# A change to a kernel

A Trainium2 kernel in raw Bass for eight cores. Each change is traced through the code before it is run; then its result is given, and at the end why.

## The inputs

From the reference program:

~~~python
D_MODEL = 2048
BATCH = 2
SEQ = 4096
DEPTH = 1
CONV_DIM = 1024
CONV_GROUPS = 8
CONV_WIDTH = 3
N_HEADS = 16
QK_NOPE_DIM = 128
QK_ROPE_DIM = 64
QK_HEAD_DIM = QK_NOPE_DIM + QK_ROPE_DIM
V_HEAD_DIM = 128
Q_LORA_RANK = 768
KV_LORA_RANK = 512
ROPE_THETA = 10000.0
Q_BLOCK = 128
D_FF = 5632
NORM_EPS = 1e-6
NEG_INF = -1e30
IN_SIZES = (CONV_DIM, CONV_DIM, CONV_DIM, Q_LORA_RANK, KV_LORA_RANK, QK_ROPE_DIM, 2 * D_MODEL)
IN_WIDTH = sum(IN_SIZES)
IN_SPLIT_IDX = tuple(int(i) for i in np.cumsum(IN_SIZES)[:-1])
kernel_name = "hybrid_gated_conv_mla_convffn_block"
def setup_inputs(seed: int = 0) -> dict:
    key = jax.random.key(seed)
    ks = jax.random.split(key, 20)
    def dense(k, fan_in, fan_out):
        return jax.random.normal(k, (DEPTH, fan_in, fan_out), jnp.float32) * fan_in ** -0.5
    def gain(k, n):
        return 1.0 + 0.02 * jax.random.normal(k, (DEPTH, n), jnp.float32)
    x = jax.random.normal(ks[0], (BATCH, SEQ, D_MODEL), jnp.float32)
    positions = jnp.broadcast_to(jnp.arange(SEQ, dtype=jnp.int32), (BATCH, SEQ))
    return {
        "x": x,
        "positions": positions,
        "ln1_g": gain(ks[1], D_MODEL),
        "w_in": dense(ks[2], D_MODEL, IN_WIDTH),
        "b_gate": 0.01 * jax.random.normal(ks[3], (DEPTH, 2 * D_MODEL), jnp.float32),
        "conv_w": jax.random.normal(ks[4], (DEPTH, CONV_WIDTH, CONV_DIM), jnp.float32) * CONV_WIDTH ** -0.5,
        "w_conv_out": dense(ks[5], CONV_DIM, D_MODEL),
        "q_a_g": gain(ks[6], Q_LORA_RANK),
        "w_q_b": dense(ks[7], Q_LORA_RANK, N_HEADS * QK_HEAD_DIM),
        "kv_a_g": gain(ks[8], KV_LORA_RANK),
        "w_kv_b": dense(ks[9], KV_LORA_RANK, N_HEADS * (QK_NOPE_DIM + V_HEAD_DIM)),
        "q_norm_g": gain(ks[10], QK_HEAD_DIM),
        "k_norm_g": gain(ks[11], QK_HEAD_DIM),
        "w_mla_out": dense(ks[12], N_HEADS * V_HEAD_DIM, D_MODEL),
        "w_o": dense(ks[13], D_MODEL, D_MODEL),
        "ln2_g": gain(ks[14], D_MODEL),
        "w_ffn_up": dense(ks[15], D_MODEL, 2 * D_FF),
        "ffn_conv_w": jax.random.normal(ks[16], (DEPTH, CONV_WIDTH, 2 * D_FF), jnp.float32) * CONV_WIDTH ** -0.5,
        "ffn_conv_b": 0.01 * jax.random.normal(ks[17], (DEPTH, 2 * D_FF), jnp.float32),
        "w_ffn_down": dense(ks[18], D_FF, D_MODEL),
    }
~~~

## The kernel

This version passes the check below. Parts that the changes do not touch are left out, as marked.

~~~python
import math
import numpy as np
import concourse.bass as bass
import concourse.mybir as mybir
from concourse.bass_utils import run_bass_kernel_spmd
F32 = mybir.dt.float32
BF16 = mybir.dt.bfloat16
I32 = mybir.dt.int32
U8 = mybir.dt.uint8
AF = mybir.ActivationFunctionType
ALU = mybir.AluOpType
D = 2048
NKEY = 4096
OWN = 1024
CH = 512
NS = 2
BQ = CH + 2
NQ = NS * BQ
NU = NQ + 4
NH = 16
DFF = 5632
EPS = 1e-6
QSCALE = 192.0 ** -0.5
# ... lines 24 to 35 stand in the diff
ARENA = 212480
A_CONST = 0
A_RING = 5888
NSLOT = 4
A_UOWN = A_RING + NSLOT * 4096
A_CT = A_UOWN + 16 * NU * 2
A_KROPE = A_CT + 32768
A_CSQ = A_KROPE + 8192
# ... lines 44 to 76 left out
    for kind, g, i in FFN_ORDER:
# ... lines 78 to 91 left out
        self.sem = nc.alloc_semaphore(name)
# ... lines 93 to 96 left out
    def up(self, *key, by=1):
        self.n += by
        assert key not in self.now, (self.name, key)
        self.now[key] = self.n
        return by
    def also(self, *key):
        self.now[key] = self.n
    def at(self, *key):
        return 1 if self.known is None else self.known[key]
QT = [(0, 344), (344, 342), (686, 342)]
UT = [(0, 344), (344, 344), (688, 344)]
GK = 512
NG = NKEY // GK
NSTG = 12
VS = 130
NPT = 6
LORD = [3, 7, 0, 1, 2, 4, 5, 6]
ACC = {"A": [0, VS, 2 * VS, 1024], "B": [512, 512 + VS, 512 + 2 * VS, 1024 + VS]}
STEPS = ([("X", pos, j) for pos in range(3) for j in range(4)]
# ... lines 116 to 133 left out
    return max(s for s, (kind, pos, j) in enumerate(STEPS) if kind in of and (len(kind) == 1 or j <= blk))
def step_cols(s):
    kind, pos, j = STEPS[s]
# ... lines 137 to 142 left out
def build_program(known=None):
    nc = bass.Bass("TRN2", target_bir_lowering=False)
    def din(name, shape, dt=F32):
        return nc.dram_tensor(name, list(shape), dt, kind="ExternalInput").ap()
    xk = din("xk", [NG * 128, 16 * GK])
    xo = din("xo", [NG * 128, 4 * CH])
    xh = din("xh", [128, 16 * 8])
    xres = din("xres", [16 * 128, NQ])
    posb = din("posb", [128, NKEY], I32)
    posh = din("posh", [128, 8], I32)
# ... lines 153 to 159 stand in the diff
    def V(off, shape, dt):
        sz = 2 if dt == BF16 else 4
        nb = int(np.prod(shape)) * sz
        assert off % 4 == 0 and off + nb <= ARENA, (off, nb)
        v = arena[:, off:off + nb].bitcast(dt)
        if len(shape) == 2:
            v = v.rearrange("p (a b) -> p a b", b=shape[1])
        if len(shape) == 3:
            v = v.rearrange("p (a b c) -> p a b c", b=shape[1], c=shape[2])
        return v
    def slots(ap, n):
        return ap.rearrange("p (s c) -> p s c", c=n)
    PS = [nc.alloc_psum_tensor("ps%d" % i, [128, 512], F32)[:, :] for i in range(4)]
# ... lines 173 to 175 left out
    PS += [nc.alloc_psum_tensor("ps7", [128, 512], F32)[:, :]]
    sigs = []
# ... lines 178 to 185 stand in the diff
    ld_xr = [sig("ld_xr%d" % c) for c in range(16)]
    st_out = [sig("st_out%d" % c) for c in range(16)]
    st_last = sig("st_last")
    p_lat, p_ql, p_sc, p_pv, p_prj, p_cv, p_gt, p_wo, p_ff = (
        sig("prod_" + n) for n in ("lat", "qlat", "scores", "pv", "proj", "conv", "gate", "wo", "ffn"))
    a_lat, a_ql, a_exp, a_prj, a_cv, a_gt, a_wo, a_ff = (
        sig("act_" + n) for n in ("lat", "qlat", "exp", "proj", "conv", "gate", "wo", "ffn"))
# ... lines 193 to 204 stand in the diff
    ident = msk[:, 128:256]
    maskh = msk[:, 256:256 + 4 * NHB]
    krss = V(a, [32], F32)
# ... lines 208 to 211 left out
    who = V(a + 644, [NTURN], I32)
    a += 644 + 4 * NTURN
    assert a <= A_RING, a
    def C(name, k=0, n=1, p=128):
        return cst[0:p, CO[name] + k:CO[name] + k + n]
# ... lines 217 to 229 left out
    cT = V(A_CT, [4, NKEY], BF16)
    kropeT = V(A_KROPE, [NKEY], BF16)
    CSq = V(A_CSQ, [NQ], F32)
    a = A_SCR
    xb = [V(a + i * 16384, [16, GK], BF16) for i in range(3)]
    a += 3 * 16384
    xob = V(a, [4, CH], F32)
    a += 8192
    wkv_sb = V(a, [16, 640], BF16)
    a += 20480
    tab = [V(a + i * 4 * GK, [GK], F32) for i in range(2)]
    a += 8 * GK
    ca, cb, cd = (4 * GK * i + a for i in range(3))
# ... lines 243 to 245 left out
    e1 = V(a, [GK], F32)
    vs = V(a + 2048, [GK], F32)
    kr = V(a + 4096, [GK], F32)
    kp = V(a + 6144, [GK], F32)
    sqkv = V(a + 8192, [4, GK], BF16)
# ... lines 251 to 253 left out
    sqh = V(a + 512, [16, 8], BF16)
    poshb = V(a + 768, [8], I32)
    tabh = V(a + 800, [8], F32)
    rxh = V(a + 832, [8], F32)
    cha, chb, chd = (a + 864 + 32 * i for i in range(3))
# ... lines 259 to 265 stand in the diff
    a += 6 * NQ * 4
    sqq = V(A_ATTW + 16384 + 128 * VS, [6, NQ], BF16)
# ... lines 268 to 283 left out
    PT = [V(a + i * 1024, [CH], BF16) for i in range(NPT)]
# ... lines 285 to 344 left out
    assert a <= ARENA, a
# ... lines 346 to 355 stand in the diff
        for k in range(16):
            st = {"start": k == 0, "stop": k == 15}
            if k % 4 == 0:
                e.wait_ge(ld_x[0][k // 4].sem, ld_x[0][k // 4].at(0))
            folded = d_lat if k % 2 else a_lat
            e.wait_ge(folded.sem, folded.at("fold", k))
            ins = e.matmul(PS[5], lhsT=wkv_sb[:, k, 512:640], rhs=xb[0][:, k, :], **st)
            if k == 15:
                ins.then_inc(p_lat.sem, p_lat.up("kr", 0))
            for m in range(4):
                ins = e.matmul(PS[1 + m], lhsT=wkv_sb[:, k, m * 128:(m + 1) * 128], rhs=xb[0][:, k, :], **st)
                if k == 15:
                    ins.then_inc(p_lat.sem, p_lat.up("kv", 0, m))
            if k % 4 == 3:
                q = k // 4
                e.wait_ge(a_lat.sem, a_lat.at("sq", 0, q))
                for kk in range(4):
                    ins = e.matmul(PS[0], lhsT=ones, rhs=sq[:, q, kk, :], start=k == 3 and kk == 0,
# ... lines 374 to 448 stand in the diff
                freed[p] = (a_ql, ("sqq", i, t))
                u += 1
                for k in range(16):
                    if i == 0 and k % 4 == 0:
                        e.wait_ge(d_lat.sem, d_lat.at("own", (k // 4 if t == 0 else 4 + k // 4), 3))
# ... lines 454 to 465 left out
            ins.then_inc(p_ql.sem, p_ql.up("ss", t))
# ... lines 467 to 527 left out
        kind, pos, j = STEPS[s]
# ... lines 529 to 533 left out
        kind, pos, j = STEPS[s]
# ... lines 535 to 538 left out
    turn = {}
    def pe_turns(e):
        e.wait_ge(ld_who.sem, ld_who.at(0))
        for pos in range(3):
            for i, (what, most) in enumerate((("q", 2 * BQ), ("far", 2048), ("near", 4 * VS))):
                turn[what, pos] = e.value_load(who[0:1, 3 * pos + i:3 * pos + i + 1]).with_bounds(
                    min_val=0, max_val=most, guaranteed_mod_val=0, out_of_modulus=4)
    def pe_scores(e, h, s):
        hb = h % 2
        kind, pos, j = STEPS[s]
# ... lines 549 to 560 left out
        freed[b] = (a_exp, ("s", h, s))
    def pe_pv(e, h, s):
        hb = h % 2
        kind, pos, j = STEPS[s]
# ... lines 565 to 599 left out
        freed[p] = (d_ev, ("hs", h))
# ... lines 601 to 612 left out
        freed[p] = (d_ev, ("ah", h))
# ... lines 614 to 621 left out
        freed[p] = (d_ev, ("a", h, x))
# ... lines 623 to 658 left out
        freed[p] = (d_cv if kind == "c" else a_cv, (kind, i, t))
# ... lines 660 to 726 left out
            e.wait_ge(a_wo.sem, a_wo.at("sq", c, t))
            ins = e.matmul(PS[p][:, 0:n], lhsT=ones, rhs=sq2[:, c % 3, off:off + n], start=c == 0, stop=c == 15)
        ins.then_inc(p_wo.sem, p_wo.up("ss", c))
# ... lines 730 to 764 left out
    def pe_ffn(e):
# ... lines 766 to 770 left out
        for kind, g, i in FFN_ORDER:
            if kind == "up":
                pe_up(e, g * 11 + i)
            elif g == 3 and i < 2:
                for half in range(2):
                    pe_down_part(e, g, i, half, 0, 10)
                if i == 1:
                    for c in range(2):
                        for half in range(2):
                            pe_down_part(e, g, c, half, 10, 11)
                        wback(("fd", g, c), p_ff)
            else:
# ... lines 783 to 799 stand in the diff
    def act_sines(e, c):
        e.wait_ge(d_lat.sem, d_lat.at("angle", c))
        if c >= 2:
            e.wait_ge(d_lat.sem, d_lat.at("csq" if c < 4 else "kp", c - 2))
        e.activation(out=tab[c % 2], in_=V(ca, [GK], F32), func=AF.Sin, scale=C("sgn")).then_inc(
# ... lines 805 to 817 stand in the diff
        return rx[ci] if ci < 2 else rx[2 + ci % 2]
# ... lines 819 to 824 stand in the diff
        e.wait_ge(a_lat.sem, a_lat.at("ln", ci))
        e.activation(out=r, in_=r, func=AF.Exp, scale=-0.5).then_inc(a_lat.sem, a_lat.up("rx", ci))
    def act_kv_square(e, ci, m):
# ... lines 828 to 872 stand in the diff
        for i in range(6):
# ... lines 874 to 881 left out
    def act_qlat_norm(e):
        for t in range(3):
            off, n = QT[t]
            e.wait_ge(p_ql.sem, p_ql.at("ss", t))
            e.activation(out=lnq[:, off:off + n], in_=PS[bank_of["qs", t]][:, 0:n], func=AF.Ln, scale=1.0 / 768,
                         bias=EPS).then_inc(a_ql.sem, a_ql.up("lnq", t))
# ... lines 888 to 939 left out
        kind, pos, j = STEPS[s]
# ... lines 941 to 995 left out
    def act_wo(e):
        e.wait_ge(d_gt.sem, d_gt.at("end"))
        e.wait_ge(p_gt.sem, p_gt.at("end"))
        for c in range(16):
            for t, (off, n) in enumerate(QT):
                e.wait_ge(d_wo.sem, d_wo.at("h", c, t))
                e.activation(out=u2[:, c, off:off + n], in_=hres[:, c, off:off + n], func=AF.Identity,
                             scale=C("g2", c)).then_inc(a_wo.sem, a_wo.up("u2", c, t))
                if c >= 3 and t == 0:
                    e.wait_ge(p_wo.sem, p_wo.at("ss", c - 3))
                e.activation(out=sq2[:, c % 3, off:off + n], in_=hres[:, c, off:off + n], func=AF.Square).then_inc(
                    a_wo.sem, a_wo.up("sq", c, t))
        e.wait_ge(p_wo.sem, p_wo.at("ss", 15))
        for t, (off, n) in enumerate(QT):
            p = (6, 7, 5)[t]
            e.activation(out=rstd2[:, off:off + n], in_=PS[p][:, 0:n], func=AF.Ln, scale=1.0 / D, bias=EPS).then_inc(
                a_wo.sem, a_wo.up("ln", t))
        for t, (off, n) in enumerate(QT):
            e.wait_ge(a_wo.sem, a_wo.at("ln", t))
            e.activation(out=rstd2[:, off:off + n], in_=rstd2[:, off:off + n], func=AF.Exp, scale=-0.5).then_inc(
# ... lines 1016 to 1021 stand in the diff
                e.wait_ge(d_ff.sem, d_ff.at(kind, j, 2))
                if j:
                    e.wait_ge(d_ff.sem, d_ff.at("f", j - 1))
                e.activation(out=y_, in_=slots(A_, BQ)[:, :, 2:BQ], func=AF.Identity, scale=C("fcw", 3 * jc + 2),
                             bias=C("fcb", jc)).then_inc(a_ff.sem, a_ff.up("y" + kind, j))
# ... lines 1027 to 1034 left out
    def dve_turns(e, c, n):
        pos, x, nf, ang, nin = angle_views(c, n)
        if c == -1:
            e.wait_ge(ld_posh.sem, ld_posh.at(0))
            pos = poshb
        else:
            e.wait_ge(ld_pos.sem, ld_pos.at(c))
        dve_step(e, e.tensor_copy(out=x, in_=pos), "posf", c)
        dve_step(e, e.tensor_scalar(out=ang, in0=x, scalar1=C("invf"), scalar2=None, op0=ALU.mult), "ang0", c)
        dve_step(e, e.scalar_tensor_tensor(out=ang, in0=x, scalar=C("invflo"), in1=ang, op0=ALU.mult, op1=ALU.add), "ang1", c)
        dve_step(e, e.tensor_scalar(out=nf, in0=ang, scalar1=INV2PI, scalar2=C("turn"), op0=ALU.mult, op1=ALU.add), "tq", c)
        dve_step(e, e.tensor_copy(out=nin, in_=nf), "ni", c)
        dve_step(e, e.tensor_copy(out=nf, in_=nin), "nf", c)
    def dve_reduce(e, c, n):
        pos, x, nf, ang, nin = angle_views(c, n)
        dve_step(e, e.scalar_tensor_tensor(out=x, in0=nf, scalar=-C1, in1=ang, op0=ALU.mult, op1=ALU.add), "r0", c)
        dve_step(e, e.scalar_tensor_tensor(out=x, in0=nf, scalar=-C2, in1=x, op0=ALU.mult, op1=ALU.add), "r1", c)
        dve_step(e, e.tensor_scalar(out=x, in0=x, scalar1=C("quarter"), scalar2=PI_LO, op0=ALU.add, op1=ALU.min), "r2", c)
        dve_step(e, e.tensor_scalar(out=x, in0=x, scalar1=-PI_LO, scalar2=None, op0=ALU.max), "angle", c)
    def dve_angles(e, c, n):
        dve_turns(e, c, n)
        dve_reduce(e, c, n)
    def dve_halo(e):
        e.wait_ge(a_lat.sem, a_lat.at("sin", -1))
        e.tensor_scalar(out=slots(CSq, BQ)[:, :, 0:2], in0=slots(tabh[:, 0:4], 2), scalar1=C("gq2"), scalar2=None,
                        op0=ALU.mult).then_inc(d_lat.sem, d_lat.up("csqh"))
        e.wait_ge(ld_xh.sem, ld_xh.at(0))
        e.wait_ge(a_lat.sem, a_lat.at("sqh"))
        dve_step(e, e.tensor_tensor(out=xhb, in0=xhb, in1=C("g1", 0, 16).unsqueeze(2).to_broadcast([128, 16, 8]),
                                    op=ALU.mult), "xhg")
        e.wait_ge(a_lat.sem, a_lat.at("rx", -1))
        for s in range(NS):
            e.tensor_tensor(out=u_own[:, :, BQ * s:BQ * s + 2], in0=xhb[:, :, 2 * s:2 * s + 2],
                            in1=rxh[:, 2 * s:2 * s + 2].unsqueeze(1).to_broadcast([128, 16, 2]), op=ALU.mult).then_inc(
                d_lat.sem, d_lat.up("uh", s))
        e.tensor_tensor(out=u_own[:, :, NQ:NU], in0=xhb[:, :, 4:8],
                        in1=rxh[:, 4:8].unsqueeze(1).to_broadcast([128, 16, 4]), op=ALU.mult).then_inc(
# ... lines 1072 to 1084 stand in the diff
            e.wait_ge(a_lat.sem, a_lat.at("sqkr", ci - 1))
        e.tensor_tensor(out=kr, in0=PS[5], in1=r, op=ALU.mult).then_inc(d_lat.sem, d_lat.up("kr", ci))
        e.wait_ge(d_lat.sem, d_lat.at("kr", ci))
        e.wait_ge(a_lat.sem, a_lat.at("sin", ci))
        if ci:
# ... lines 1090 to 1102 stand in the diff
        for k in range(4):
# ... lines 1104 to 1125 stand in the diff
        e.tensor_tensor(out=gqe, in0=C("gqn"), in1=C("gkn"), op=ALU.mult).then_inc(d_set.sem, d_set.up("gqe"))
        dve_fold(e, 1)
        dve_turns(e, 0, GK)
        dve_fold(e, 3)
# ... lines 1130 to 1140 stand in the diff
            off, n = QT[t]
            e.wait_ge(a_ql.sem, a_ql.at("rq", t))
            for i in range(6):
                e.scalar_tensor_tensor(out=qn[:, i, off:off + n], in0=qlatf[:, i, off:off + n], scalar=C("qag", i),
                                       in1=rstdq[:, off:off + n], op0=ALU.mult, op1=ALU.mult).then_inc(
# ... lines 1146 to 1361 left out
        for A_, y_, jc, nm, kind in ((Ag[ab], yg3, j, "yg", "g"), (Au[ab], yu3, 44 + j, "y", "u")):
# ... lines 1363 to 1365 left out
            e.scalar_tensor_tensor(out=y_, in0=A3[:, :, 1:BQ - 1], scalar=C("fcw", 3 * jc + 1), in1=y_, op0=ALU.mult,
                                   op1=ALU.add).then_inc(d_ff.sem, d_ff.up(nm + "1", j))
            e.wait_ge(d_ff.sem, d_ff.at(nm + "1", j))
            e.scalar_tensor_tensor(out=y_, in0=A3[:, :, 0:BQ - 2], scalar=C("fcw", 3 * jc), in1=y_, op0=ALU.mult,
                                   op1=ALU.add).then_inc(d_ff.sem, d_ff.up(nm, j))
# ... lines 1371 to 1375 left out
    def dve_down(e, g, c):
        h3 = slots(hres[:, c, :], BQ)
        for half in range(2):
# ... lines 1379 to 1384 left out
            if g == 3:
                out = obuf[c % 2][:, 512 * half:512 * half + 512]
                if c >= 2:
                    e.wait_ge(st_out[c - 2].sem, st_out[c - 2].at(0))
# ... lines 1389 to 1394 stand in the diff
                dve_up(e, g * 11 + i)
            else:
                dve_down(e, g, i)
    def pool_weights(e, b):
# ... lines 1399 to 1403 left out
        e.dma_start(out=ring[:, s, 0:k * n], in_=wall[WOFF[b]:WOFF[b + 1]].rearrange("(p f) -> p f", p=128)).then_inc(
            ld_w[s].sem, ld_w[s].up(b, by=16))
    def pool_mask(e, h, s):
        own = PT[s % NPT][:, 0:128]
        e.wait_ge(a_exp.sem, a_exp.at("s", h, s))
        e.tensor_tensor(out=own, in0=own, in1=maskd, op=ALU.mult).then_inc(m_msk.sem, m_msk.up("d", h, s))
# ... lines 1410 to 1432 stand in the diff
        e.wait_ge(ld_msk.sem, ld_msk.at(0))
# ... lines 1434 to 1440 left out
                pool_weights(e, head + 2 * h)
                pool_weights(e, head + 2 * h + 1)
# ... lines 1443 to 1469 stand in the diff
        for c in range(16):
            e.dma_start(out=hres[:, c, :], in_=xres[c * 128:(c + 1) * 128, :]).then_inc(
                ld_xr[c].sem, ld_xr[c].up(0, by=16))
# ... lines 1473 to 1477 left out
        e.dma_start(out=outT[15 * 128:, 0:512], in_=obuf[1][:, 0:512]).then_inc(st_out[15].sem, st_out[15].up(0, by=16))
        e.wait_ge(d_ff.sem, d_ff.at("h", 3, 15, 1))
        e.dma_start(out=outT[15 * 128:, 512:1024], in_=obuf[1][:, 512:1024]).then_inc(st_last.sem, st_last.up(0, by=16))
        for c in range(16):
# ... lines 1482 to 1489 stand in the diff
        pe_gates(e)
# ... lines 1491 to 1531 left out
def prepare_inputs(x, positions, ln1_g, w_in, b_gate, conv_w, w_conv_out, q_a_g, w_q_b, kv_a_g, w_kv_b,
# ... lines 1533 to 1535 left out
    positions = np.asarray(positions)
# ... lines 1537 to 1551 stand in the diff
           "w_o": np.asarray(w_o, f32)[0], "w_up": np.asarray(w_ffn_up, f32)[0], "w_dn": np.asarray(w_ffn_down, f32)[0]}
    wall = np.empty((WTOTAL,), f32)
    for i, (key, f, r0, k, c0, n) in enumerate(WBLOCKS):
        wall[WOFF[i]:WOFF[i + 1]].reshape(128, k, n)[...] = \
            fam[f][r0:r0 + k * 128, c0:c0 + n].reshape(k, 128, n).transpose(1, 0, 2)
    cst = np.zeros((128, NC_CONST), f32)
    def put(name, arr):
        arr = np.asarray(arr, f32)
        cst[0:arr.shape[0], CO[name]:CO[name] + arr.shape[1]] = arr
# ... lines 1561 to 1563 left out
    put("convw", np.stack([_chunked(cw[k], 8) for k in range(3)], axis=2).reshape(128, 24))
    put("qag", _chunked(np.asarray(q_a_g, f32)[0], 6))
    put("kvag", _chunked(np.asarray(kv_a_g, f32)[0], 4))
# ... lines 1567 to 1575 stand in the diff
    put("fcb", _chunked(np.asarray(ffn_conv_b, f32)[0], 88))
    inv64 = 10000.0 ** (-np.arange(0, 64, 2, dtype=np.float64) / 64.0)
    inv_freq = inv64.astype(f32)
# ... lines 1579 to 1588 stand in the diff
        b, j = divmod(c, 4)
        own, groups = _chunks(j), _groups(j)
        korder = np.concatenate([np.arange(CH) + CH * groups[pos] for pos in LORD])
        halo = np.concatenate([CH * g + d + np.arange(2) for d in (-2, -4) for g in own])
        qorder = np.concatenate([CH * g + np.arange(-2, CH) for g in own])
        xb = np.concatenate([np.zeros((4, D), f32), x[b]], axis=0)
# ... lines 1595 to 1605 left out
        msk = np.zeros((128, NMSK), f32)
# ... lines 1607 to 1633 left out
~~~

## The check

Each version is built for the chip and then run in the instruction-level simulator with its race detector on. The run must end, and the outputs must be finite and agree with the reference within bounds. A version can fail by a data race, a semaphore race, a deadlock, NaN or inf, wrong values, a read of memory that it has not written, or a refusal by the build. The simulator fills memory that was never written with NaN and refuses most reads of bytes that still belong to an earlier tile.

## Change 1, to the kernel above

~~~diff
--- before.py
+++ after.py
@@ -24,12 +24,13 @@
 _c = {}
 _o = 0
 for _n, _w in [("g1", 16), ("bgate", 32), ("convw", 24), ("qag", 6), ("kvag", 4), ("gqn", 1), ("gq2", 1),
-               ("gkn", 1), ("gk2", 1), ("g2", 16), ("fcw", 264), ("fcb", 88),
-               ("invf", 1), ("invflo", 1), ("sgn", 1), ("turn", 1), ("quarter", 1), ("fold", 128)]:
+               ("gkn", 1), ("gk2", 1), ("g2", 16),
+               ("invf", 1), ("invflo", 1), ("sgn", 1), ("turn", 1), ("quarter", 1), ("fold", 128), ("fcw", 264), ("fcb", 88)]:
     _c[_n] = _o
     _o += _w
 CO = _c
 NC_CONST = _o
+NC_FIRST = CO["fcw"]
 NHB = 28
 NMSK = 128 + 128 + 4 * NHB
 NTURN = 9
@@ -153,7 +154,7 @@
     whod = din("who", [1, NTURN], I32)
     cstd = din("cst", [128, NC_CONST])
     mskd = din("msk", [128, NMSK])
-    wkvin = din("wkvin", [128, 16 * 640])
+    wkvin = din("wkvin", [128, 16 * 576])
     wall = din("wall", [WTOTAL])
     outT = nc.dram_tensor("outT", [D, OWN], F32, kind="ExternalOutput").ap()
     arena = nc.alloc_sbuf_tensor("arena", [128, ARENA], U8)
@@ -178,8 +179,8 @@
     def sig(name):
         sigs.append(Sig(nc, name, known))
         return sigs[-1]
-    ld_cst, ld_msk, ld_xh, ld_posh, ld_pos, ld_xo, ld_who = (
-        sig("ld_" + n) for n in ("cst", "msk", "xh", "posh", "pos", "xo", "who"))
+    ld_cst, ld_fcw, ld_msk, ld_xh, ld_posh, ld_pos, ld_xo, ld_who = (
+        sig("ld_" + n) for n in ("cst", "fcw", "msk", "xh", "posh", "pos", "xo", "who"))
     ld_x = [[sig("ld_x%d%d" % (b, q)) for q in range(4)] for b in range(3)]
     ld_wkv = [sig("ld_wkv%d" % i) for i in range(NSTG)]
     ld_w = [sig("ld_w%d" % s) for s in range(NSLOT)]
@@ -193,12 +194,14 @@
     d_set, d_lat, d_ql, d_prj, d_ev, d_cv, d_gt, d_wo, d_ff = (
         sig("dve_" + n) for n in ("setup", "lat", "qlat", "proj", "evac", "conv", "gate", "wo", "ffn"))
     m_msk = sig("masks")
+    m_ss = sig("token_squares")
     a = A_CONST
     cst = V(a, [NC_CONST], F32)
     a += NC_CONST * 4
     ones = V(a, [128], BF16)
     halfs = V(a + 256, [128], BF16)
-    a += 512
+    onesf = V(a + 512, [128], F32)
+    a += 1024
     msk = V(a, [NMSK], BF16)
     a += NMSK * 2
     maskd = msk[:, 0:128]
@@ -259,7 +262,8 @@
     a += 960
     assert a <= ARENA, a
     sq = ring.rearrange("p s (k n) -> p s k n", n=GK)
-    stage = [V(A_CT + 2560 * i, [640], F32) for i in range(NSTG)]
+    sums = V(A_CT, [4, NKEY // 2], F32)[:, :, 5 * GK // 2:7 * GK // 2]
+    stage = [V(A_CT + 2304 * i, [576], F32) for i in range(NSTG)]
     qn = V(A_SCR, [6, NQ], BF16)
     a = A_SCR + 6 * NQ * 2
     qlatf = V(a, [6, NQ], F32)
@@ -346,10 +350,10 @@
     yg3, yu3 = slots(yg, CH), slots(yu, CH)
     bank_of = {}
     def pe_halo(e):
-        e.wait_ge(d_set.sem, d_set.at("ones"))
         e.wait_ge(a_lat.sem, a_lat.at("sqh"))
+        e.wait_ge(d_lat.sem, d_lat.at("vs", 0))
         for k in range(16):
-            ins = e.matmul(PS[6][:, 0:8], lhsT=ones, rhs=sqh[:, k, :], start=k == 0, stop=k == 15)
+            ins = e.matmul(PS[7][:, 0:8], lhsT=ones, rhs=sqh[:, k, :], start=k == 0, stop=k == 15)
         ins.then_inc(p_lat.sem, p_lat.up("ssh"))
     def pe_first(e):
         e.wait_ge(d_set.sem, d_set.at("ones"))
@@ -374,75 +378,102 @@
                                    stop=k == 15 and kk == 3)
         ins.then_inc(p_lat.sem, p_lat.up("ss", 0))
         p_lat.also("xq", 0, 3)
-    def pe_squares(e, ci, half):
-        if half == 0:
-            e.wait_ge(d_lat.sem, d_lat.at("e1", ci - 1))
-        for k in range(8 * half, 8 * half + 8):
+    def pe_squares(e, ci, q):
+        if q == 0:
+            e.wait_ge(d_lat.sem, d_lat.at("krope", ci - 1))
+        e.wait_ge(a_lat.sem, a_lat.at("sq", ci, q))
+        for k in range(4):
+            ins = e.matmul(PS[0], lhsT=ones, rhs=sq[:, q, k, :], start=q == 0 and k == 0, stop=q == 3 and k == 3)
+        ins.then_inc(p_lat.sem, p_lat.up("ss" if q == 3 else "sq", ci, *(() if q == 3 else (q,))))
+    def pe_square_sum(e, ci):
+        e.wait_ge(d_lat.sem, d_lat.at("krope", ci - 1))
+        e.wait_ge(m_ss.sem, m_ss.at("sum", ci))
+        e.matmul(PS[0], lhsT=onesf, rhs=sums[:, 0, :], start=True, stop=True).then_inc(p_lat.sem, p_lat.up("ss", ci))
+    def pe_rope(e, ci, q0=0, q1=4):
+        if q0 == 0:
+            e.wait_ge(d_lat.sem, d_lat.at("krss", ci - 1))
+        for k in range(4 * q0, 4 * q1):
             if k % 4 == 0:
-                e.wait_ge(a_lat.sem, a_lat.at("sq", ci, k // 4))
-            ins = e.matmul(PS[0], lhsT=ones, rhs=sq[:, k // 4, k % 4, :], start=k == 0, stop=k == 15)
-        if half:
-            ins.then_inc(p_lat.sem, p_lat.up("ss", ci))
-    def pe_rope(e, ci):
-        e.wait_ge(d_lat.sem, d_lat.at("krss", ci - 1))
-        for k in range(16):
+                e.wait_ge(ld_x[ci % 3][k // 4].sem, ld_x[ci % 3][k // 4].at(ci))
             ins = e.matmul(PS[5], lhsT=wkv_sb[:, k, 512:640], rhs=xb[ci % 3][:, k, :], start=k == 0, stop=k == 15)
-        ins.then_inc(p_lat.sem, p_lat.up("kr", ci))
+        if q1 == 4:
+            ins.then_inc(p_lat.sem, p_lat.up("kr", ci))
     def pe_rope_sums(e, ci):
-        if ci:
-            e.wait_ge(d_lat.sem, d_lat.at("krope", ci - 1))
-        else:
-            e.wait_ge(a_lat.sem, a_lat.at("ln", -1))
+        e.wait_ge(d_lat.sem, d_lat.at("e1", ci))
         e.wait_ge(d_lat.sem, d_lat.at("kp", ci))
-        e.matmul(PS[6], lhsT=C("fold", 0, 128), rhs=kp, start=True, stop=True).then_inc(p_lat.sem, p_lat.up("kf", ci))
+        e.matmul(PS[0], lhsT=C("fold", 0, 128), rhs=kp, start=True, stop=True).then_inc(p_lat.sem, p_lat.up("kf", ci))
         e.wait_ge(a_lat.sem, a_lat.at("sqkr", ci))
         for bb in range(4):
             ins = e.matmul(PS[5][:, bb:bb + 1], lhsT=sqkr[:, bb * 128:(bb + 1) * 128], rhs=halfs[:, 0:1], start=True,
                            stop=True)
         ins.then_inc(p_lat.sem, p_lat.up("krss", ci))
-    def pe_group(e, ci):
-        for m in range(4):
-            if ci:
-                e.wait_ge(d_lat.sem, d_lat.at("c", ci - 1, m))
-                for k in range(16):
-                    ins = e.matmul(PS[1 + m], lhsT=wkv_sb[:, k, m * 128:(m + 1) * 128], rhs=xb[ci % 3][:, k, :],
-                                   start=k == 0, stop=k == 15)
-                    if m == 3 and k in (3, 7, 11):
-                        ins.then_inc(p_lat.sem, p_lat.up("xq", ci, k // 4))
-                ins.then_inc(p_lat.sem, p_lat.up("kv", ci, m))
-                if m == 3:
-                    p_lat.also("xq", ci, 3)
-            if m == 1 and ci:
-                pe_rope_sums(e, ci)
+    def kv_bank(ci, m):
+        return (1, 2, 3, 4, 6)[(4 * ci + m) % 5]
+    def pe_kv(e, ci, m, q0=0, q1=4):
+        if q0 == 0 and (ci, m) != (1, 0):
+            e.wait_ge(d_lat.sem, d_lat.at("c", *divmod(4 * ci + m - 5, 4)))
+        for k in range(4 * q0, 4 * q1):
+            if k % 4 == 0 and m == 0:
+                e.wait_ge(ld_x[ci % 3][k // 4].sem, ld_x[ci % 3][k // 4].at(ci))
+            ins = e.matmul(PS[kv_bank(ci, m)], lhsT=wkv_sb[:, k, m * 128:(m + 1) * 128], rhs=xb[ci % 3][:, k, :],
+                           start=k == 0, stop=k == 15)
+            if m == 3 and k in (3, 7, 11):
+                ins.then_inc(p_lat.sem, p_lat.up("xq", ci, k // 4))
+        if q1 == 4:
+            ins.then_inc(p_lat.sem, p_lat.up("kv", ci, m))
+            if m == 3:
+                p_lat.also("xq", ci, 3)
+    def pe_kv_sums(e, ci):
         if ci:
-            if ci + 1 < NG:
-                pe_squares(e, ci + 1, 0)
             e.wait_ge(d_lat.sem, d_lat.at("vs", ci - 1))
+        if ci == 1:
+            e.wait_ge(a_lat.sem, a_lat.at("ln", -1))
         for m in range(4):
             e.wait_ge(a_lat.sem, a_lat.at("sqkv", ci, m))
             ins = e.matmul(PS[7], lhsT=ones, rhs=sqkv[:, m, :], start=m == 0, stop=m == 3)
         ins.then_inc(p_lat.sem, p_lat.up("kvss", ci))
-        if ci == 0:
-            pe_rope_sums(e, ci)
-            pe_squares(e, ci + 1, 0)
+    def pe_second(e):
+        pe_kv_sums(e, 0)
+        for m in range(4):
+            pe_kv(e, 1, m, 0, 2)
+        pe_rope_sums(e, 0)
+        pe_kv(e, 1, 0, 2, 4)
+        pe_rope(e, 1)
+        for q in range(4):
+            pe_squares(e, 1, q)
+        pe_halo(e)
+        for m in range(1, 4):
+            pe_kv(e, 1, m, 2, 4)
+        pe_rope_sums(e, 1)
+        pe_kv_sums(e, 1)
+        pe_rope(e, 2)
+        for q in range(4):
+            pe_squares(e, 2, q)
+    def pe_group(e, ci):
+        for m in range(4):
+            pe_kv(e, ci, m)
+            if m == 2:
+                pe_rope_sums(e, ci)
         if ci + 1 < NG:
-            pe_squares(e, ci + 1, 1)
+            pe_square_sum(e, ci + 1)
+        pe_kv_sums(e, ci)
+        if ci + 1 < NG:
             pe_rope(e, ci + 1)
     def pe_latents(e):
         pe_first(e)
-        pe_halo(e)
-        for ci in range(NG):
+        pe_second(e)
+        for ci in range(2, NG):
             pe_group(e, ci)
         p_lat.also("end")
-    freed = {0: (d_lat, ("e1", NG - 1)), 5: (d_lat, ("krss", NG - 1)), 6: (d_lat, ("krope", NG - 1)),
-             7: (d_lat, ("vs", NG - 1)), **{1 + m: (d_lat, ("c", NG - 1, m)) for m in range(4)}}
+    freed = {0: (d_lat, ("krope", NG - 1)), 5: (d_lat, ("krss", NG - 1)), 7: (d_lat, ("vs", NG - 1)),
+             **{kv_bank(*divmod(i, 4)): (d_lat, ("c", *divmod(i, 4))) for i in range(4 * NG - 5, 4 * NG)}}
     def pe_qlat(e):
         u = 0
         for i in range(6):
             wv = wblock(e, ("qlat", i))
             for t in range(3):
                 off, n = QT[t]
-                p = (0, 5, 6, 7, 1, 2, 3, 4)[u % 8]
+                p = (3, 5, 0, 7, 4, 6, 1, 2)[u % 8]
                 s, key = freed[p]
                 e.wait_ge(s.sem, s.at(*key))
                 bank_of["ql", i, t] = p
@@ -783,17 +814,16 @@
                 for half in range(2):
                     pe_down_part(e, g, i, half, 0, 11)
                 wback(("fd", g, i), p_ff)
-    def act_halo(e):
+    def act_halo_square(e):
         e.wait_ge(ld_xh.sem, ld_xh.at(0))
         e.activation(out=sqh, in_=xhb, func=AF.Square).then_inc(a_lat.sem, a_lat.up("sqh"))
-        e.wait_ge(ld_cst.sem, ld_cst.at(0))
+    def act_halo_sine(e):
         e.wait_ge(d_lat.sem, d_lat.at("angle", -1))
         e.activation(out=tabh, in_=V(cha, [8], F32), func=AF.Sin, scale=C("sgn")).then_inc(
             a_lat.sem, a_lat.up("sin", -1))
-        act_sines(e, 0)
-        act_rms(e, 0)
+    def act_halo_rms(e):
         e.wait_ge(p_lat.sem, p_lat.at("ssh"))
-        e.activation(out=rxh, in_=PS[6][:, 0:8], func=AF.Ln, scale=1.0 / D, bias=EPS).then_inc(
+        e.activation(out=rxh, in_=PS[7][:, 0:8], func=AF.Ln, scale=1.0 / D, bias=EPS).then_inc(
             a_lat.sem, a_lat.up("ln", -1))
         e.wait_ge(a_lat.sem, a_lat.at("ln", -1))
         e.activation(out=rxh, in_=rxh, func=AF.Exp, scale=-0.5).then_inc(a_lat.sem, a_lat.up("rx", -1))
@@ -805,13 +835,17 @@
             a_lat.sem, a_lat.up("sin", c))
     def act_fold(e, k):
         e.wait_ge(ld_wkv[k % NSTG].sem, ld_wkv[k % NSTG].at(k))
-        e.activation(out=wkv_sb[:, k, :], in_=stage[k % NSTG], func=AF.Identity, scale=C("g1", k)).then_inc(
-            a_lat.sem, a_lat.up("fold", k))
+        e.activation(out=wkv_sb[:, k, 0:512], in_=stage[k % NSTG][:, 0:512], func=AF.Identity, scale=C("g1", k)).then_inc(
+            a_lat.sem, a_lat.up("fold0", k))
+        e.activation(out=slots(wkv_sb[:, k, 512:640], 64), in_=stage[k % NSTG][:, 512:576].unsqueeze(1).to_broadcast(
+            [128, 2, 64]), func=AF.Identity, scale=C("g1", k)).then_inc(a_lat.sem, a_lat.up("fold", k))
     def act_square(e, ci, q):
         b = ci % 3
         e.wait_ge(ld_x[b][q].sem, ld_x[b][q].at(ci))
-        if ci and q == 0:
-            e.wait_ge(p_lat.sem, p_lat.at("ss", ci - 1))
+        if 1 <= ci <= 3:
+            e.wait_ge(p_lat.sem, p_lat.at("ss", ci - 1) if q == 3 or ci == 1 else p_lat.at("sq", ci - 1, q))
+        if ci > 3:
+            e.wait_ge(m_ss.sem, m_ss.at("q", ci - 1, q))
         e.activation(out=sq[:, q], in_=xb[b][:, 4 * q:4 * q + 4, :], func=AF.Square).then_inc(
             a_lat.sem, a_lat.up("sq", ci, q))
     def rx_of(ci):
@@ -819,6 +853,8 @@
     def act_rms(e, ci):
         e.wait_ge(p_lat.sem, p_lat.at("ss", ci))
         r = rx_of(ci)
+        if ci == 0:
+            e.wait_ge(d_lat.sem, d_lat.at("e1", 0))
         if ci >= 4:
             e.wait_ge(d_lat.sem, d_lat.at("kr", ci - 2))
         e.activation(out=r, in_=PS[0], func=AF.Ln, scale=1.0 / D, bias=EPS).then_inc(a_lat.sem, a_lat.up("ln", ci))
@@ -828,45 +864,71 @@
         e.wait_ge(p_lat.sem, p_lat.at("kv", ci, m))
         if ci and m == 0:
             e.wait_ge(p_lat.sem, p_lat.at("kvss", ci - 1))
-        e.activation(out=sqkv[:, m, :], in_=PS[1 + m], func=AF.Square).then_inc(a_lat.sem, a_lat.up("sqkv", ci, m))
-    def act_group(e, ci):
+        e.activation(out=sqkv[:, m, :], in_=PS[kv_bank(ci, m)], func=AF.Square).then_inc(a_lat.sem, a_lat.up("sqkv", ci, m))
+    def act_key_square(e, ci):
         e.wait_ge(d_lat.sem, d_lat.at("kr", ci))
         if ci:
             e.wait_ge(p_lat.sem, p_lat.at("krss", ci - 1))
         e.activation(out=sqkr, in_=kr, func=AF.Square).then_inc(a_lat.sem, a_lat.up("sqkr", ci))
-        if ci == 0:
-            for m in range(4):
-                act_kv_square(e, 0, m)
-            for q in range(4):
-                act_square(e, 1, q)
-        else:
-            if ci + 1 < NG:
-                act_square(e, ci + 1, 0)
-                act_square(e, ci + 1, 1)
-            act_kv_square(e, ci, 0)
-            if ci + 1 < NG:
-                act_square(e, ci + 1, 2)
-            act_kv_square(e, ci, 1)
-            if ci + 1 < NG:
-                act_square(e, ci + 1, 3)
-            act_kv_square(e, ci, 2)
-            act_kv_square(e, ci, 3)
-        if ci + 1 < NG:
-            act_sines(e, ci + 1)
+    def act_kv_norm(e, ci):
         e.wait_ge(d_lat.sem, d_lat.at("vs", ci))
         e.activation(out=vs, in_=vs, func=AF.Ln, scale=1.0 / 512).then_inc(a_lat.sem, a_lat.up("lnkv", ci))
         e.wait_ge(a_lat.sem, a_lat.at("lnkv", ci))
         e.activation(out=vs, in_=vs, func=AF.Exp, scale=-0.5).then_inc(a_lat.sem, a_lat.up("rkv", ci))
+    def act_first_groups(e):
+        for m in range(4):
+            act_kv_square(e, 0, m)
+        act_kv_norm(e, 0)
+        act_rms(e, 0)
+        act_square(e, 1, 0)
+        act_key_square(e, 0)
+        for q in range(1, 4):
+            act_square(e, 1, q)
+        act_halo_square(e)
+        act_sines(e, 1)
+        act_rms(e, 1)
+        act_halo_rms(e)
+        act_key_square(e, 1)
+        act_square(e, 2, 0)
+        act_kv_square(e, 1, 0)
+        act_square(e, 2, 1)
+        act_kv_square(e, 1, 1)
+        act_kv_square(e, 1, 2)
+        act_kv_square(e, 1, 3)
+        act_square(e, 2, 2)
+        act_kv_norm(e, 1)
+        act_square(e, 2, 3)
+        act_rms(e, 2)
+        act_square(e, 3, 0)
+        act_square(e, 3, 1)
+        act_sines(e, 2)
+        act_key_square(e, 2)
+        act_square(e, 3, 2)
+    def act_group(e, ci):
+        if ci + 1 < NG:
+            act_square(e, ci + 1, 3)
+        if ci > 2:
+            act_key_square(e, ci)
+        for m in range(4):
+            act_kv_square(e, ci, m)
+            if m and ci + 2 < NG:
+                act_square(e, ci + 2, m - 1)
+        act_kv_norm(e, ci)
         if ci + 1 < NG:
             act_rms(e, ci + 1)
+            act_sines(e, ci + 1)
+        if ci == 3:
+            act_halo_sine(e)
     def act_latents(e):
         e.wait_ge(ld_cst.sem, ld_cst.at(0))
         for q in range(4):
             act_fold(e, 4 * q)
             act_square(e, 0, q)
             act_fold(e, 4 * q + 2)
-        act_halo(e)
-        for ci in range(NG):
+            if q == 1:
+                act_sines(e, 0)
+        act_first_groups(e)
+        for ci in range(2, NG):
             act_group(e, ci)
         a_lat.also("end")
     def act_qlat(e):
@@ -1016,6 +1078,7 @@
                 a_wo.sem, a_wo.up("r2", t))
         a_wo.also("end")
     def act_ffn(e):
+        e.wait_ge(ld_fcw.sem, ld_fcw.at(0))
         for j in range(44):
             ab = j % 2
             for A_, y_, jc, kind in ((Ag[ab], yg3, j, "g"), (Au[ab], yu3, 44 + j, "u")):
@@ -1072,13 +1135,12 @@
             d_lat.sem, d_lat.up("uh", NS))
     def dve_fold(e, k):
         e.wait_ge(ld_wkv[k % NSTG].sem, ld_wkv[k % NSTG].at(k))
-        e.tensor_scalar(out=wkv_sb[:, k, :], in0=stage[k % NSTG], scalar1=C("g1", k), scalar2=None, op0=ALU.mult).then_inc(
-            d_lat.sem, d_lat.up("fold", k))
-    def dve_group(e, ci):
-        r = rx_of(ci)
-        ts = tab[ci % 2]
-        pos = LORD[ci]
-        cols = slice(pos * GK, (pos + 1) * GK)
+        e.tensor_scalar(out=wkv_sb[:, k, 0:512], in0=stage[k % NSTG][:, 0:512], scalar1=C("g1", k), scalar2=None,
+                        op0=ALU.mult).then_inc(d_lat.sem, d_lat.up("fold0", k))
+        e.tensor_scalar(out=slots(wkv_sb[:, k, 512:640], 64), in0=stage[k % NSTG][:, 512:576].unsqueeze(1).to_broadcast(
+            [128, 2, 64]), scalar1=C("g1", k), scalar2=None, op0=ALU.mult).then_inc(d_lat.sem, d_lat.up("fold", k))
+    def dve_key(e, ci):
+        r, ts = rx_of(ci), tab[ci % 2]
         e.wait_ge(a_lat.sem, a_lat.at("rx", ci))
         e.wait_ge(p_lat.sem, p_lat.at("kr", ci))
         if ci:
@@ -1090,13 +1152,17 @@
             e.wait_ge(p_lat.sem, p_lat.at("kf", ci - 1))
         e.scalar_tensor_tensor(out=kp, in0=kr, scalar=C("gk2"), in1=ts, op0=ALU.mult, op1=ALU.mult).then_inc(
             d_lat.sem, d_lat.up("kp", ci))
+    def dve_mean(e, ci):
+        e.wait_ge(p_lat.sem, p_lat.at("ss", ci))
         if ci:
+            e.wait_ge(a_lat.sem, a_lat.at("ln", ci))
             e.wait_ge(d_lat.sem, d_lat.at("vs", ci - 1))
         e.tensor_scalar(out=e1, in0=PS[0], scalar1=512 * EPS / D, scalar2=512 * EPS * EPS, op0=ALU.mult,
                         op1=ALU.add).then_inc(d_lat.sem, d_lat.up("e1", ci))
-        if ci < 2:
-            e.tensor_scalar(out=CSq[:, ci * BQ + 2:(ci + 1) * BQ], in0=ts, scalar1=C("gq2"), scalar2=None,
-                            op0=ALU.mult).then_inc(d_lat.sem, d_lat.up("csq", ci))
+    def dve_query_table(e, ci):
+        e.tensor_scalar(out=CSq[:, ci * BQ + 2:(ci + 1) * BQ], in0=tab[ci % 2], scalar1=C("gq2"), scalar2=None,
+                        op0=ALU.mult).then_inc(d_lat.sem, d_lat.up("csq", ci))
+    def dve_own(e, ci):
         own = slice(BQ * (ci // 4) + 2, BQ * (ci // 4) + BQ)
         e.wait_ge(ld_xo.sem, ld_xo.at(ci))
         e.wait_ge(a_lat.sem, a_lat.at("rx", ci // 4))
@@ -1104,22 +1170,61 @@
             kk = 4 * (ci % 4) + k
             e.scalar_tensor_tensor(out=u_own[:, kk, own], in0=xob[:, k, :], scalar=C("g1", kk), in1=rx[ci // 4],
                                    op0=ALU.mult, op1=ALU.mult).then_inc(d_lat.sem, d_lat.up("own", ci, k))
+    def dve_key_out(e, ci):
+        pos = LORD[ci]
         e.wait_ge(p_lat.sem, p_lat.at("kf", ci))
-        e.tensor_copy(out=kropeT[:, cols], in_=PS[6]).then_inc(d_lat.sem, d_lat.up("krope", ci))
+        e.tensor_copy(out=kropeT[:, pos * GK:(pos + 1) * GK], in_=PS[0]).then_inc(d_lat.sem, d_lat.up("krope", ci))
         e.wait_ge(p_lat.sem, p_lat.at("krss", ci))
         e.tensor_copy(out=krss[:, 4 * pos:4 * pos + 4], in_=PS[5][:, 0:4]).then_inc(d_lat.sem, d_lat.up("krss", ci))
-        if ci + 1 < NG:
-            dve_angles(e, ci + 1, GK)
+    def dve_kv_sum(e, ci):
         e.wait_ge(p_lat.sem, p_lat.at("kvss", ci))
         if ci:
             e.wait_ge(d_lat.sem, d_lat.at("c", ci - 1, 3))
         e.wait_ge(d_lat.sem, d_lat.at("e1", ci))
         e.tensor_tensor(out=vs, in0=PS[7], in1=e1, op=ALU.add).then_inc(d_lat.sem, d_lat.up("vs", ci))
+    def dve_kv(e, ci):
+        cols = slice(LORD[ci] * GK, (LORD[ci] + 1) * GK)
         e.wait_ge(a_lat.sem, a_lat.at("rkv", ci))
+        if ci == NG - 2:
+            e.wait_ge(p_lat.sem, p_lat.at("ss", NG - 1))
         for m in range(4):
-            e.scalar_tensor_tensor(out=cT[:, m, cols], in0=PS[1 + m], scalar=C("kvag", m), in1=vs,
+            e.scalar_tensor_tensor(out=cT[:, m, cols], in0=PS[kv_bank(ci, m)], scalar=C("kvag", m), in1=vs,
                                    op0=ALU.mult, op1=ALU.mult).then_inc(d_lat.sem, d_lat.up("c", ci, m))
+    def dve_first_groups(e):
+        dve_mean(e, 0)
+        dve_kv_sum(e, 0)
+        dve_kv(e, 0)
+        dve_key(e, 0)
+        dve_key_out(e, 0)
+        dve_angles(e, 1, GK)
+        dve_query_table(e, 0)
+        dve_mean(e, 1)
+        dve_key(e, 1)
+        dve_query_table(e, 1)
+        dve_key_out(e, 1)
+        dve_kv_sum(e, 1)
+        dve_kv(e, 1)
+        dve_angles(e, 2, GK)
+    def dve_group(e, ci):
+        dve_mean(e, ci)
+        dve_key(e, ci)
+        dve_own(e, (0, 1, 3, 5, 6, 7)[ci - 2])
+        dve_key_out(e, ci)
+        if ci + 1 < NG:
+            dve_turns(e, ci + 1, GK)
+        dve_kv_sum(e, ci)
+        if ci + 1 < NG:
+            dve_reduce(e, ci + 1, GK)
+        dve_kv(e, ci)
+        if ci == 2:
+            dve_angles(e, -1, 8)
+        if ci == 3:
+            dve_own(e, 2)
+        if ci == 4:
+            dve_own(e, 4)
+            dve_halo(e)
     def dve_latents(e):
+        e.memset(onesf, 1.0)
         e.memset(ones, 1.0)
         e.memset(halfs, 0.5).then_inc(d_set.sem, d_set.up("ones"))
         e.wait_ge(ld_cst.sem, ld_cst.at(0))
@@ -1130,11 +1235,9 @@
         dve_reduce(e, 0, GK)
         for k in range(5, 16, 2):
             dve_fold(e, k)
-        dve_angles(e, -1, 8)
-        for ci in range(NG):
+        dve_first_groups(e)
+        for ci in range(2, NG):
             dve_group(e, ci)
-            if ci == 0:
-                dve_halo(e)
         d_lat.also("end")
     def dve_qlat(e):
         for t in range(3):
@@ -1389,6 +1492,7 @@
             e.tensor_tensor(out=out, in0=PS[p], in1=hv, op=ALU.add).then_inc(
                 d_ff.sem, d_ff.up("h", g, c, half))
     def dve_ffn(e):
+        e.wait_ge(ld_fcw.sem, ld_fcw.at(0))
         e.wait_ge(p_wo.sem, p_wo.at("ss", 15))
         for kind, g, i in FFN_ORDER:
             if kind == "up":
@@ -1410,23 +1514,48 @@
     def pool_halo_mask(e, h):
         e.wait_ge(a_exp.sem, a_exp.at("h", h))
         e.tensor_tensor(out=PH, in0=PH, in1=maskh, op=ALU.mult).then_inc(m_msk.sem, m_msk.up("h", h))
+    def pool_square_add(e, ci, q):
+        if q == 1 and ci == 3:
+            e.wait_ge(d_lat.sem, d_lat.at("fold", 15))
+            e.wait_ge(a_lat.sem, a_lat.at("fold", 14))
+        elif q == 1:
+            e.wait_ge(p_lat.sem, p_lat.at("ss", ci - 1))
+        e.wait_ge(a_lat.sem, a_lat.at("sq", ci, q))
+        if q > 1:
+            e.wait_ge(m_ss.sem, m_ss.at("q", ci, q - 1))
+        e.tensor_tensor(out=sums, in0=sums if q > 1 else sq[:, 0], in1=sq[:, q], op=ALU.add).then_inc(
+            m_ss.sem, m_ss.up("q", ci, q))
+        if q == 1:
+            m_ss.also("q", ci, 0)
+    def pool_square_end(e, ci):
+        e.wait_ge(m_ss.sem, m_ss.at("q", ci, 3))
+        e.tensor_tensor(out=sums[:, 0:2], in0=sums[:, 0:2], in1=sums[:, 2:4], op=ALU.add).then_inc(
+            m_ss.sem, m_ss.up("pair", ci))
+        e.wait_ge(m_ss.sem, m_ss.at("pair", ci))
+        e.tensor_tensor(out=sums[:, 0], in0=sums[:, 0], in1=sums[:, 1], op=ALU.add).then_inc(
+            m_ss.sem, m_ss.up("sum", ci))
     def pool_program(e):
         for ci in range(NG):
             b = ci % 3
             for q in range(4):
-                if ci == 0 and q:
-                    e.wait_ge(a_lat.sem, a_lat.at("fold", 4 * q - 4))
                 if ci == 1 and q < 2:
                     e.wait_ge(a_lat.sem, a_lat.at("fold", 12 + 2 * q))
                 if ci == 2 and q == 0:
                     e.wait_ge(p_lat.sem, p_lat.at("kv", 0, 3))
                 if ci >= 3:
+                    e.wait_ge(a_lat.sem, a_lat.at("sq", ci - 3, q))
                     e.wait_ge(p_lat.sem, p_lat.at("xq", ci - 3, q if ci > 3 else 3))
                 e.dma_start(out=xb[b][:, 4 * q:4 * q + 4, :],
                             in_=xk[ci * 128:(ci + 1) * 128, q * 4 * GK:(q + 1) * 4 * GK].rearrange(
                                 "p (k n) -> p k n", n=GK)).then_inc(ld_x[b][q].sem, ld_x[b][q].up(ci, by=16))
+            if ci >= 4:
+                for q in range(1, 4):
+                    pool_square_add(e, ci - 1, q)
+                pool_square_end(e, ci - 1)
         e.dma_start(out=msk, in_=mskd).then_inc(ld_msk.sem, ld_msk.up(0, by=16))
-        e.wait_ge(p_lat.sem, p_lat.at("ss", NG - 1))
+        for q in range(1, 4):
+            pool_square_add(e, NG - 1, q)
+        pool_square_end(e, NG - 1)
         head = windex["hq", 3]
         for b in range(head):
             pool_weights(e, b)
@@ -1443,27 +1572,33 @@
         for b in range(head + 2 * (NH - 1), len(WBLOCKS)):
             pool_weights(e, b)
     def sync_program(e):
-        e.dma_start(out=cst, in_=cstd).then_inc(ld_cst.sem, ld_cst.up(0, by=16))
+        e.dma_start(out=who[0:1, :], in_=whod).then_inc(ld_who.sem, ld_who.up(0, by=16))
+        e.dma_start(out=cst[:, 0:NC_FIRST], in_=cstd[:, 0:NC_FIRST]).then_inc(ld_cst.sem, ld_cst.up(0, by=16))
         for k in range(16):
             if k >= NSTG:
                 folded = d_lat if k % 2 else a_lat
                 e.wait_ge(folded.sem, folded.at("fold", k - NSTG))
-            e.dma_start(out=stage[k % NSTG], in_=wkvin[:, k * 640:(k + 1) * 640]).then_inc(
+            e.dma_start(out=stage[k % NSTG], in_=wkvin[:, k * 576:(k + 1) * 576]).then_inc(
                 ld_wkv[k % NSTG].sem, ld_wkv[k % NSTG].up(k, by=16))
             if k == 1:
                 e.dma_start(out=V(ca, [GK], I32), in_=posb[:, 0:GK]).then_inc(ld_pos.sem, ld_pos.up(0, by=16))
+        e.wait_ge(a_lat.sem, a_lat.at("sin", 0))
+        e.dma_start(out=V(ca, [GK], I32), in_=posb[:, GK:2 * GK]).then_inc(ld_pos.sem, ld_pos.up(1, by=16))
         e.dma_start(out=poshb, in_=posh).then_inc(ld_posh.sem, ld_posh.up(0, by=16))
         e.dma_start(out=xhb, in_=xh.rearrange("p (k n) -> p k n", n=8)).then_inc(ld_xh.sem, ld_xh.up(0, by=16))
-        e.dma_start(out=who[0:1, :], in_=whod).then_inc(ld_who.sem, ld_who.up(0, by=16))
-        for ci in range(NG):
-            if ci:
-                e.wait_ge(d_lat.sem, d_lat.at("own", ci - 1, 3))
-            e.dma_start(out=xob, in_=xo[ci * 128:(ci + 1) * 128, :].rearrange("p (k n) -> p k n", n=CH)).then_inc(
-                ld_xo.sem, ld_xo.up(ci, by=16))
-            if ci + 1 < NG:
-                e.wait_ge(a_lat.sem, a_lat.at("sin", ci))
-                e.dma_start(out=V(ca, [GK], I32), in_=posb[:, (ci + 1) * GK:(ci + 2) * GK]).then_inc(
-                    ld_pos.sem, ld_pos.up(ci + 1, by=16))
+        e.wait_ge(a_lat.sem, a_lat.at("sq", 1, 2))
+        for kind, i in (("pos", 2), ("xo", 0), ("pos", 3), ("xo", 1), ("pos", 4), ("xo", 2), ("xo", 3), ("pos", 5),
+                        ("xo", 4), ("pos", 6), ("xo", 5), ("xo", 6), ("pos", 7), ("xo", 7)):
+            if kind == "pos":
+                e.wait_ge(a_lat.sem, a_lat.at("sin", i - 1))
+                e.dma_start(out=V(ca, [GK], I32), in_=posb[:, i * GK:(i + 1) * GK]).then_inc(
+                    ld_pos.sem, ld_pos.up(i, by=16))
+            else:
+                if i:
+                    e.wait_ge(d_lat.sem, d_lat.at("own", i - 1, 3))
+                e.dma_start(out=xob, in_=xo[i * 128:(i + 1) * 128, :].rearrange("p (k n) -> p k n", n=CH)).then_inc(
+                    ld_xo.sem, ld_xo.up(i, by=16))
+        e.dma_start(out=cst[:, NC_FIRST:], in_=cstd[:, NC_FIRST:]).then_inc(ld_fcw.sem, ld_fcw.up(0, by=16))
         e.wait_ge(p_gt.sem, p_gt.at("end"))
         e.wait_ge(d_gt.sem, d_gt.at("end"))
         e.wait_ge(a_gt.sem, a_gt.at("gb", 15, 2))
@@ -1482,8 +1617,8 @@
             e.wait_ge(st_out[c].sem, st_out[c].at(0))
         e.wait_ge(st_last.sem, st_last.at(0))
     def tensor_program(e):
+        pe_turns(e)
         pe_latents(e)
-        pe_turns(e)
         pe_qlat(e)
         pe_attention(e)
         pe_conv(e)
@@ -1537,15 +1672,12 @@
     w_in0 = np.asarray(w_in, f32)[0]
     wq0 = np.asarray(w_q_b, f32)[0]
     kr0 = 4352
-    wkvin = np.concatenate([w_in0[:, 3840:kr0], w_in0[:, kr0 + 32:kr0 + 64], w_in0[:, kr0:kr0 + 32],
-                            w_in0[:, kr0:kr0 + 64]], axis=1)
-    wkvin = np.ascontiguousarray(wkvin.reshape(16, 128, 640).transpose(1, 0, 2)).reshape(128, 16 * 640)
+    wkvin = np.ascontiguousarray(w_in0[:, 3840:kr0 + 64].reshape(16, 128, 576).transpose(1, 0, 2)).reshape(128, 16 * 576)
     wqp = np.empty((NH, 768, 256), f32)
     for h in range(NH):
         b0 = h * 192
         wqp[h, :, 0:128] = wq0[:, b0:b0 + 128]
-        wqp[h, :, 128:160] = wq0[:, b0 + 160:b0 + 192]
-        wqp[h, :, 160:192] = wq0[:, b0 + 128:b0 + 160]
+        wqp[h, :, 128:192] = wq0[:, b0 + 128:b0 + 192]
         wqp[h, :, 192:256] = wq0[:, b0 + 128:b0 + 192]
     fam = {"w_in": w_in0, "wqp": wqp.reshape(NH * 768, 256), "w_kvb": np.asarray(w_kv_b, f32)[0],
            "w_co": np.asarray(w_conv_out, f32)[0], "w_mo": np.asarray(w_mla_out, f32)[0],
@@ -1567,9 +1699,9 @@
     gq = np.asarray(q_norm_g, f32)[0]
     gk = np.asarray(k_norm_g, f32)[0]
     put("gqn", gq[0:128, None])
-    put("gq2", np.concatenate([gq[160:192], gq[128:160], gq[128:192]])[:, None])
+    put("gq2", np.concatenate([gq[128:192], gq[128:192]])[:, None])
     put("gkn", gk[0:128, None])
-    put("gk2", np.concatenate([gk[160:192], gk[128:160], gk[128:192]])[:, None])
+    put("gk2", np.concatenate([gk[128:192], gk[128:192]])[:, None])
     put("g2", _chunked(np.asarray(ln2_g, f32)[0], 16))
     fw_ = np.asarray(ffn_conv_w, f32)[0]
     put("fcw", np.stack([_chunked(fw_[k], 88) for k in range(3)], axis=2).reshape(128, 264))
@@ -1579,10 +1711,11 @@
     inv_lo = (inv64 - inv_freq.astype(np.float64)).astype(f32)
     put("invf", np.concatenate([inv_freq] * 4)[:, None])
     put("invflo", np.concatenate([inv_lo] * 4)[:, None])
-    put("sgn", np.concatenate([-np.ones(32, f32), np.ones(96, f32)])[:, None])
+    put("sgn", np.concatenate([np.ones(32, f32), -np.ones(32, f32), np.ones(64, f32)])[:, None])
     put("turn", np.concatenate([np.zeros(64, f32), np.full(64, 0.25, f32)])[:, None])
     put("quarter", np.concatenate([np.zeros(64, f32), np.full(64, math.pi / 2.0, f32)])[:, None])
-    put("fold", np.tile(np.eye(64, dtype=f32), (2, 2)))
+    eye, swap = np.eye(64, dtype=f32), np.roll(np.eye(64, dtype=f32), 32, axis=0)
+    put("fold", np.block([[eye, swap], [swap, eye]]))
     in_maps = []
     p = np.arange(128)[:, None]
     for c in range(8):
~~~

### Trace

1. The diff in order.
 - Constants: `fcw` and `fcb` move last, `NC_FIRST` splits the load.
 - `wkvin` shrinks from 640 to 576 columns per chunk.
 - Signals `ld_fcw` and `m_ss`; tile `onesf`, 512 bytes.
 - `sums` and a smaller `stage`, both aliases on `A_CT`.
 - PE: halo in PS[7], square sums in PS[0], `kv_bank` rotating over banks 1, 2, 3, 4, 6, new `pe_second`, new `freed` map.
 - ACT: halo split in three, split folds, `act_square` waits, `act_first_groups`.
 - FFN: `ld_fcw` waits on ACT and DVE.
 - DVE: group split into parts and reordered.
 - Pool: square adds, one dropped wait and one added wait on the `xb` loads.
 - Sync: new order of loads. PE: `pe_turns` moves first.
 - Host: unswapped rope columns, new `sgn` and `fold`.

2. Constant space. NC_CONST = 16+32+24+6+4+1+1+1+1+16+5+128+264+88 = 587, hence 2348 bytes. Adding 1024 and NMSK 368*2 = 736 gives 4108, and 644+36 gives 4788, under 5888 on the printed increments. `fcw` and `fcb` are read in `act_ffn` and `dve_up`; both parents now begin with `e.wait_ge(ld_fcw.sem, ld_fcw.at(0))`. `onesf` is set before `halfs`, whose memset carries the "ones" increment that `pe_first` waits for.

3. Aliases on `A_CT`. `stage` ends at 12*2304 = 27648, inside 32768. `sums` covers bytes 5120 to 7168 of each 8192-byte row, which are columns 2560 to 3583 of `cT`, positions 5 and 6. LORD gives these to ci = 6 and 7. Could ci = 6 overwrite live sums? `if ci == NG - 2` waits for `ss` of group 7, the last reader. Against the staged weights, the Pool's first add waits for folds 15 and 14; each engine's folds run in order, so these cover the others.

4. Rope arithmetic. With `sgn` = +32, -32, +64, partitions 0 to 31 hold k1*sin, 32 to 63 hold -k2*sin, 64 to 127 hold k*cos. `swap[p, j]` is 1 at p = (j+32)%64. Output j < 32 is k1*sin + k2*cos, j in 32..63 is k1*cos - k2*sin: the rotated vector with halves exchanged. Outputs 64 to 127 are in natural order. A dot product needs only that queries use the same order; the query lines are omitted.

5. Order of the first groups. `pe_rope_sums(0)` needs `e1`(0), `kp`(0) and `sqkr`(0). DVE issues `dve_mean(0)`, `dve_kv_sum(0)`, `dve_kv(0)`, `dve_key(0)`; ACT issues `act_kv_norm(0)`, `act_rms(0)`, `act_square(1,0)`, `act_key_square(0)`. `act_rms(0)` waits only for `e1`(0), so the chain advances. `act_sines(1)` needs `angle`(1), issued after `dve_key_out(0)`, whose PE inputs do not need `sin`(1). No cycle appears here.

6. Banks. (1,0) is index 4, bank 6, fresh. (1,1) is bank 1 and waits for `c`(0,0); (1,2) waits for `c`(0,1). (7,3) is index 31, bank 2; the last five indices 27 to 31 give banks 3, 4, 6, 1, 2, each entered once in `freed`. PS[7] passes from `kvss`(0) to the halo after `vs`(0), then to `kvss`(1) after `ln`(-1). Closed.

7. Reuse of `xb`. Group 4 loads into buffer 4%3 = 1, held by group 1. The Pool waits `a_lat.at("sq", ci - 3, q)` and `p_lat.at("xq", ci - 3, q if ci > 3 else 3)`, so for q = 0 these are `sq`(1,0) and `xq`(1,0). Who raises `xq`(1,0)? `if m == 3 and k in (3, 7, 11)` in `pe_kv`. In `pe_second` the first calls are `pe_kv(e, 1, m, 0, 2)` for m = 0 to 3. The call with m = 3 runs k = 0 to 7, so it raises `xq`(1,0) at k = 3 and `xq`(1,1) at k = 7.

8. Which reads of quarters 0 and 1 of `xb[1]` follow that? The PE goes on to `pe_rope_sums(e, 0)`, `pe_kv(e, 1, 0, 2, 4)` (quarters 2 and 3), then `pe_rope(e, 1)`, whose loop over k = 0 to 15 reads `xb[ci % 3][:, k, :]`. Quarter 0 and quarter 1 are thus read again after their release was signalled. In the old code `pe_rope(e, ci + 1)` preceded all of that group's kv matmuls, so the release was then the last read.

9. Does another wait order the load after the rope read? `sq`(1,0) is issued on ACT before `act_key_square(0)`; `pe_rope_sums(0)` waits for `sqkr`(0), and `pe_rope(1)` follows it. So `sq`(1,0) is satisfied before the rope read begins. The Pool's preceding waits, for group 3, are `sq`(0,q) and `xq`(0,3), older still. `sq`(1,1) follows on ACT and depends only on loads and `ss`(0). The first Pool square add comes after all four group 4 DMAs. `ld_x[1][0].at(1)` on the PE is already met and does not hold a later DMA. The write of group 4 into `xb[1]` quarters 0 and 1 is therefore unordered with `pe_rope(1)`.

10. Quarters 2 and 3: `xq`(1,2) comes from `pe_kv(1, 3, 2, 4)`, after the rope, and is sound. From group 2 onward `pe_rope(ci)` precedes `pe_kv(ci)`, so the fault is confined to group 1. The Trainium skill's overview says engines synchronize only through semaphores, so a probable delay in the DMA queue orders nothing.

11. The remaining squares: `act_square(2,q)` waits for `sq`(1,q) on the PE, and from ci = 4 for the Pool's adds. `sums` reuse in group ci waits for `ss`(ci-1). Both hold.

12. Forecast: the missing order between the group 4 load and `pe_rope(1)` holds on every schedule, whatever the timing, and a race detector should report it. Wrong values would be only a consequence; the omitted query lines are a lesser doubt.

Verdict before the run: it fails with a data race (chance of passing: 8 in 100).

### Result

The version failed with a data race.

~~~text
RaceCondition: Single-core race (core 0)
READ(arena) without proper synchronization with prior op WRITE(arena) that updates ld_x10 to 32, but this READ only waited on ld_x10 >= 16. The prior op is SDMA packets on SWDGE queue 0 (qPoolDynamic) engines 0,1,2,3,4,5,6,7,8,9,10,11,12,13,14,15 (#16 on engine 0).
Prior Instruction I-32583 :  PL DMACopy out=[dt.bfloat16@arena_set+58376:[[106240, 128], [1, 2048]]] in=[dt.float32@xk_set+4194304:[[8192, 128], [1, 2048]]] queue=qPoolDynamic mode=Copy oob_is_err=True cce_op=AluOpType.bypass single_packet=False ant_dge_precooked=False  update:S[ld_x10]+=16
Current Instruction I-251 :  PE Matmult out=[dt.float32@acc_set+512:[[1536, 128], [1, 512]]] in=[dt.bfloat16@arena_set+58376:[[106240, 128], [1, 512]], dt.bfloat16@arena_set+79368:[[106240, 128], [1, 128]]] start_tensor_calc=True stop_tensor_calc=False tile_size=(128, 128) tile_position=(0, 0) 
~~~

## Why change 1 failed

Another version passed the same check. Against the failing version:

~~~diff
--- before.py
+++ after.py
@@ -1544,7 +1544,7 @@
                     e.wait_ge(p_lat.sem, p_lat.at("kv", 0, 3))
                 if ci >= 3:
                     e.wait_ge(a_lat.sem, a_lat.at("sq", ci - 3, q))
-                    e.wait_ge(p_lat.sem, p_lat.at("xq", ci - 3, q if ci > 3 else 3))
+                    e.wait_ge(p_lat.sem, p_lat.at("xq", ci - 3, q if ci > 4 else 3))
                 e.dma_start(out=xb[b][:, 4 * q:4 * q + 4, :],
                             in_=xk[ci * 128:(ci + 1) * 128, q * 4 * GK:(q + 1) * 4 * GK].rearrange(
                                 "p (k n) -> p k n", n=GK)).then_inc(ld_x[b][q].sem, ld_x[b][q].up(ci, by=16))
~~~

The rule, from the message, is that a read must be ordered with a write to the same bytes; the code lacks that order. The writer `I-32583` loads from `xk_set+4194304` = 4*128*8192, so group 4, quarter 0, into `xb[1]`. The reader `I-251` waited only for `ld_x10 >= 16`, group 1's load. Its operands, 512 elements into the accumulator (likely PS[5]) and `wkv_sb` column 512 at k = 0, mark it as the first matmul of `pe_rope(e, 1)`.

The Pool releases that load on `xq`(1,0). `pe_second` runs `pe_kv(e, 1, m, 0, 2)` first, and m = 3 raises `xq`(1,0) and `xq`(1,1), before `pe_rope(e, 1)` reads quarters 0 and 1 again. `sq`(1,0) does not order it either. In the kernel before the change, `pe_rope(e, ci + 1)` came before all that group's kv matmuls, so `xq` followed it.

The repair makes group 4 wait for `xq`(1,3), raised by the last matmul of `pe_kv(e, 1, 3, 2, 4)`, after the rope. The Trainium skill's TensorE page says matmuls complete in program order, so this cures the race. A chip's result could be wrong: the engines synchronise only through semaphores, and the rope may read group 4's tokens (not run).

The trace in hindsight. The forecast was right, by the right cause: steps 7 and 8 decided it and step 9 closed the other orderings. The message names the same buffer and quarter.

Step 11 is false in "`act_square(2,q)` waits for `sq`(1,q)": for q = 3 the code waits for `ss`(1). The conclusion stands. Step 5 is false in "`act_rms(0)` waits only for `e1`(0)": it first waits for `ss`(0), and between its two activations for its own `ln`(0). The chain still advances, because `dve_mean(0)` itself waits for `ss`(0) before it raises `e1`(0).

Step 4 and the end of step 12 rested on left-out query lines. The version that passed keeps the new `fold` and `sgn`, so the simulator's value check settles that doubt; its pass also shows no cycle there, as step 5 found.

To carry over. When a change moves matmuls between groups, check that the increment releasing a loaded buffer still follows every later read of that quarter, including reads by a different matmul sequence.
